# A change to a kernel

A Trainium2 kernel in Tile. Each change is traced through the code before it is run; then its result is given, and at the end why.

## The inputs

From the reference program:

~~~python
D_MODEL = 2048
BATCH = 1
SEQ = 256
DEPTH = 1
DEC_BATCH = 8
DEC_SEQ = 4
PAST_LEN = 1024
PAGE_SIZE = 128
MIX_DIM = D_MODEL
CONV_DIM = MIX_DIM // 2
ATTN_DIM = MIX_DIM - CONV_DIM
HEAD_DIM = 128
N_HEADS = ATTN_DIM // HEAD_DIM
CONV_W = 3
D_FF = 256 * ((8 * D_MODEL // 3 + 255) // 256)
PLE_DIM = 256
Q_BLOCK = 128
N_IN = 3 * CONV_DIM + 3 * ATTN_DIM + N_HEADS
EPS = 1e-6
SCALE = HEAD_DIM ** -0.5
kernel_name = "hymba_fox_shortconv_macaron_step"
_drawn_inputs = setup_inputs
def setup_inputs(seed: int = 0) -> dict:
    key = jax.random.key(seed)
    ks = jax.random.split(key, 32)
    n_pages = PAST_LEN // PAGE_SIZE
    n_used = DEC_BATCH * n_pages
    n_pool = n_used + max(1, n_used // 4)
    nrm = jax.random.normal
    f32 = jnp.float32
    page_table = jax.random.permutation(ks[0], n_pool)[:n_used].reshape(DEC_BATCH, n_pages).astype(jnp.int32)
    def gain(k, n):
        return 1.0 + 0.05 * nrm(k, (DEPTH, n), f32)
    return {
        "x_prompt": nrm(ks[1], (BATCH, SEQ, D_MODEL), f32),
        "x_sample": nrm(ks[2], (DEC_BATCH, DEC_SEQ, D_MODEL), f32),
        "p_prompt": nrm(ks[3], (DEPTH, BATCH, SEQ, PLE_DIM), f32),
        "p_sample": nrm(ks[4], (DEPTH, DEC_BATCH, DEC_SEQ, PLE_DIM), f32),
        "cache_k": nrm(ks[5], (DEPTH, n_pool, PAGE_SIZE, N_HEADS, HEAD_DIM), f32),
        "cache_v": nrm(ks[6], (DEPTH, n_pool, PAGE_SIZE, N_HEADS, HEAD_DIM), f32),
        "cache_logf": jax.nn.log_sigmoid(2.0 + nrm(ks[7], (DEPTH, n_pool, PAGE_SIZE, N_HEADS), f32)),
        "state_conv": nrm(ks[8], (DEPTH, DEC_BATCH, CONV_W - 1, CONV_DIM), f32),
        "page_table": page_table,
        "norm_ffn1": gain(ks[9], D_MODEL),
        "w_ffn1_gate": nrm(ks[10], (DEPTH, D_MODEL, D_FF), f32) * D_MODEL ** -0.5,
        "w_ffn1_up": nrm(ks[11], (DEPTH, D_MODEL, D_FF), f32) * D_MODEL ** -0.5,
        "w_ffn1_down": nrm(ks[12], (DEPTH, D_FF, D_MODEL), f32) * D_FF ** -0.5,
        "norm_mix": gain(ks[13], D_MODEL),
        "w_in": nrm(ks[14], (DEPTH, D_MODEL, N_IN), f32) * D_MODEL ** -0.5,
        "b_f": 2.0 + 0.5 * nrm(ks[15], (DEPTH, N_HEADS), f32),
        "conv_w": nrm(ks[16], (DEPTH, CONV_W, CONV_DIM), f32) * CONV_W ** -0.5,
        "norm_conv_out": gain(ks[17], CONV_DIM),
        "norm_attn_out": gain(ks[18], ATTN_DIM),
        "w_out": nrm(ks[19], (DEPTH, MIX_DIM, D_MODEL), f32) * MIX_DIM ** -0.5,
        "norm_ffn2": gain(ks[20], D_MODEL),
        "w_ffn2_gate": nrm(ks[21], (DEPTH, D_MODEL, D_FF), f32) * D_MODEL ** -0.5,
        "w_ffn2_up": nrm(ks[22], (DEPTH, D_MODEL, D_FF), f32) * D_MODEL ** -0.5,
        "w_ffn2_down": nrm(ks[23], (DEPTH, D_FF, D_MODEL), f32) * D_FF ** -0.5,
        "norm_ple": gain(ks[24], D_MODEL),
        "w_ple_gate": nrm(ks[25], (DEPTH, D_MODEL, D_MODEL), f32) * D_MODEL ** -0.5,
        "w_ple_proj": nrm(ks[26], (DEPTH, PLE_DIM, D_MODEL), f32) * PLE_DIM ** -0.5,
        "norm_final": 1.0 + 0.05 * nrm(ks[27], (D_MODEL,), f32),
    }
def setup_inputs(seed=0):
    import zlib
    import numpy as np
    out = dict(_drawn_inputs(seed))
    spreads = {}
    factors = {'norm_ffn2': 4.126, 'norm_ple': 8.0}
    for name, (base, spread) in spreads.items():
        noise = np.random.default_rng([zlib.crc32(name.encode()), seed]).standard_normal(out[name].shape)
        drawn = base * np.exp(spread * noise) if base else spread * noise
        out[name] = __import__('jax').numpy.asarray(drawn.astype(out[name].dtype))
    for name, factor in factors.items():
        out[name] = (out[name] * factor).astype(out[name].dtype)
    return out
~~~

## The kernel

This version passes the check below. Parts that the changes do not touch are left out, as marked.

~~~python
from contextlib import ExitStack
import numpy as np
import concourse.bass as bass
import concourse.tile as tile
from concourse import mybir
F32 = mybir.dt.float32
F32R = mybir.dt.float32r
I32 = mybir.dt.int32
AF = mybir.ActivationFunctionType
ALU = mybir.AluOpType
AX = mybir.AxisListType
PSUM = bass.MemoryType.PSUM
DRAM = bass.MemoryType.DRAM
P = 128
D = 2048
KT = D // P
SEQ = 256
DB = 8
DT = 4
NS = DB * DT
NT = SEQ + NS
DFF = 5632
NH = 8
CB = 8
PAGES = 8
PLE = 256
EPS = 1e-6
SCALE = P ** -0.5
NEG = -1e30
UE = 2 + SEQ + DB * 6
# ... lines 31 to 36 stand in the diff
    b, h, t = rows // 32, rows % 32 // 4, rows % 4
    parts = []
    def put(name, a):
        a = np.asarray(a, np.float32)
        full = np.zeros((P, a.shape[1]), np.float32)
        full[: a.shape[0]] = a
        at = sum(x.shape[1] for x in parts)
        CONST_COLS[name] = (a.shape[0], at, at + a.shape[1])
# ... lines 45 to 47 left out
    put("meancol", np.full((P, 1), 1.0 / D))
# ... lines 49 to 57 left out
    pb, pg = np.arange(64) // PAGES, np.arange(64) % PAGES
# ... lines 59 to 62 left out
def build(nc, tc, ctx, A, O):
    def pool(name, bufs=1, to=ctx, **k):
        return to.enter_context(tc.tile_pool(name=name, bufs=bufs, reuse_waits="tile", **k))
    v, s, g, pe, sy = nc.vector, nc.scalar, nc.gpsimd, nc.tensor, nc.sync
    cst = pool("cst")
    xp = pool("xp")
    rawp = pool("rawp", RAW)
    wsp = pool("wsp", HALVES)
    drp = pool("drp", space=DRAM)
    ps = pool("ps", 1, space=PSUM)
    def bank(tag, bufs):
# ... lines 74 to 80 stand in the diff
        n = names[spare["at"] % len(names)]
        return bank(n, dict(spare["tags"])[n])
    cols = A["consts"].shape[1]
    C = cst.tile([P, cols], F32, name="consts")
    h = cst.tile([P, KT, NT], F32, name="h")
    def const(name):
        r, a, b = CONST_COLS[name]
        return C[:r, a:b]
    ident = const("ident")
    gT = cst.tile([P, 120], F32, name="gT")
    G = {}
    def load_gains(names, at, eng):
        rows = sum(A[n].shape[0] for n in names) // P
        t = W["xs" if at == 0 else "f1"][0].tile([rows, P], F32, name=f"gn{at}", bufs=1)
        r = 0
        for name in names:
            n = A[name].shape[0] // P
            d = eng.dma_start(t[r:r + n, :], A[name].rearrange("(k p) -> k p", p=P))
            if eng is sy:
                tc.keep_in_program_order(d)
            G[name] = at + r
            r += n
        return t, at
    def turn_gains(t, at):
# ... lines 105 to 107 left out
        v.tensor_copy(gT[:, at:at + r], b[:, :r])
# ... lines 109 to 111 left out
    bf = cst.tile([NH, 1], F32, name="bf")
    wf = cst.tile([P, KT, NH], F32, name="wf")
    pidx = cst.tile([64, 1], I32, name="pidx")
    ptb = cst.tile([P, 64], I32, name="ptb")
    idx = cst.tile([P, 64], I32, name="idx")
    def small_loads():
        for to, src in ((bf, A["b_f"].rearrange("(h o) -> h o", o=1)),
                        (wf, A["w_in"][:, 6144:6152].rearrange("(k p) c -> p k c", p=P)),
                        (pidx, A["page_table"].rearrange("b (g o) -> (b g) o", o=1)),
                        (ptb, A["page_table"].rearrange("b g -> (b g)").partition_broadcast(P))):
            tc.keep_in_program_order(sy.dma_start(to, src))
        v.tensor_scalar(idx, ptb, float(P), const("iota"), ALU.mult, ALU.add)
    rs = cst.tile([P, NT], F32, name="rs")
    acc = cst.tile([P, NT], F32, name="acc")
    acc2 = cst.tile([P, NT], F32, name="acc2")
    ones = const("ones")
    diag = cst.tile([P, NT], F32, name="diag")
    n0, n1, n2 = (cst.tile([P, 3], F32, name=f"n{i}") for i in range(3))
    v.memset(n0, 1.0)
    def inv_rms(squares, width):
        m = ktbank()
        for j in range(2):
            pe.matmul(m[:, j:j + 1], squares[:, j * P:j * P + P], const("meancol"), start=True, stop=True)
        pe.matmul(m[:NS, 2:3], squares[:, SEQ:], const("meancol"), start=True, stop=True)
        v.tensor_scalar(n0[:, 0:2], m[:, 0:2], float(D // width), EPS, ALU.mult, ALU.add)
        v.tensor_scalar(n0[:NS, 2:3], m[:NS, 2:3], float(D // width), EPS, ALU.mult, ALU.add)
        s.activation(n1, n0, AF.Sqrt)
        v.reciprocal(n2, n1)
        v.scalar_tensor_tensor(n1, n2, -0.5, n0, ALU.mult, ALU.mult)
        v.tensor_tensor(n1, n1, n2, ALU.mult)
        v.scalar_tensor_tensor(n2, n1, 1.5, n2, ALU.add, ALU.mult)
        return n2
# ... lines 144 to 150 stand in the diff
        for j, n in enumerate((P, P, NS)):
            c = slice(j * P, j * P + n)
            v.tensor_scalar(diag[:n, c], ident[:n, :n], r[:n, j:j + 1], None, ALU.mult)
            pe.matmul(b[:, c], ones[:n, :P], diag[:n, c], start=True, stop=True)
        v.tensor_copy(out, b[:, :NT])
# ... lines 156 to 159 left out
    def new_x():
        X["hi"] = xp.tile([P, KT, NT], F32R, name="xh", tag="xh")
        X["lo"] = xp.tile([P, KT, NT], F32R, name="xl", tag="xl")
# ... lines 163 to 175 stand in the diff
    def load_upto(n):
        while state["loaded"] < min(n, len(items)):
            it = items[state["loaded"]]
            if it["kind"] == "w":
                t = rawp.tile([P, it["nk"], 256], F32, name="wraw", tag="raw")
                d = sy.dma_start(t, it["src"].rearrange("(k p) c -> p k c", p=P))
                if state["used"] < 24:
                    tc.keep_in_program_order(d)
            else:
                t = rawp.tile([P, NH * P], F32, name="page", tag="raw")
                g.indirect_dma_start(out=t, out_offset=None, in_=it["src"],
# ... lines 187 to 200 left out
            it["parts"][j] = (hi, lo)
            state["split"] += 1
    def weight(src, k0, nk, c0):
# ... lines 204 to 210 stand in the diff
        for ci, ks in enumerate(chunks):
# ... lines 212 to 218 stand in the diff
                for b in range(2):
                    o = st["ps"][b][:, :NT]
                    for j, k in enumerate(ks):
                        hi, lo = it["parts"][j // 2 * 2]
                        w = slice(b * P, b * P + P)
                        xh, xl = act(k_of(k))
                        f = ci == 0 and j == 0
                        l = last and j == len(ks) - 1
                        pe.matmul(o, hi[:, j % 2, w], xh, start=f, stop=False)
                        pe.matmul(o, hi[:, j % 2, w], xl, start=False, stop=False)
                        pe.matmul(o, lo[:, j % 2, w], xh, start=False, stop=l)
# ... lines 230 to 236 stand in the diff
            out.append(([it], fn))
        return out
    def run_steps():
        for its, _ in steps:
            items.extend(its)
            for it in its:
                if it["kind"] == "w":
                    halves.extend((it, j) for j in range(0, it["nk"], 2))
        for its, fn in steps:
# ... lines 246 to 248 left out
    def do(fn):
        steps.append(([], fn))
    deferred = []
    def defer(fn, chunks=1):
        deferred.append((state["chunk"] + chunks, fn))
    def run_deferred(force=False):
        due = [d for d in deferred if force or d[0] <= state["chunk"]]
        for d in due:
            deferred.remove(d)
        for _, fn in due:
# ... lines 259 to 265 stand in the diff
        for gi, grp in enumerate(groups):
            def start():
                H["hi"] = work().tile([P, 8, NT], F32R, name="hh", tag="hh", bufs=2)
                H["lo"] = work().tile([P, 8, NT], F32R, name="hl", tag="hl", bufs=2)
            do(start)
            for pi, pr in enumerate(grp):
                sg = {}
                def gate(b, o, sg=sg):
                    w = work()
                    t = w.tile([P, NT], F32, name="tg", tag="tg", bufs=2)
                    v.tensor_tensor(t, o, rs, ALU.mult)
                    u = w.tile([P, NT], F32, name="sg", tag="sg", bufs=2)
                    s.activation(u, t, AF.Silu)
                    r = w.tile([P, NT], F32, name="sr", tag="sr", bufs=3)
                    g.tensor_tensor(r, u, rs, ALU.mult)
                    sg[b] = r
                def up(b, o, sg=sg, pi=pi):
                    t = work().tile([P, NT], F32, name="hd", tag="hd", bufs=2)
                    v.tensor_tensor(t, o, sg[b], ALU.mult)
# ... lines 285 to 291 stand in the diff
            lastg = gi == len(groups) - 1
            for ob in range(KT // 2):
                def down(b, o, ob=ob, lastg=lastg):
                    k = 2 * ob + b
                    v.scalar_tensor_tensor(h[:, k, :], o, 0.5, h[:, k, :], ALU.mult, ALU.add)
                    if lastg:
                        if k == 0:
                            new_x()
# ... lines 300 to 306 stand in the diff
        W[name] = (pool(name, to=st, side=side), st)
    def closed(name):
        W.pop(name)[1].close()
    def x_load(c):
        xs = W["xs"][0]
        cs = slice(c * 256, c * 256 + 256)
        xa = xs.tile([P, 2, 256], F32, name="xa", tag="xa", bufs=8)
        xb = xs.tile([NS, 256], F32, name="xb", tag="xb", bufs=8)
        tc.keep_in_program_order(sy.dma_start(xa, A["x_prompt"][:, cs].rearrange("(j p) c -> p j c", p=P)))
        tc.keep_in_program_order(sy.dma_start(xb, A["x_sample"][:, cs]))
# ... lines 317 to 326 left out
    def x_squares(c):
        for k in range(4 * c, 4 * c + 4):
            squares(k, W["xs"][0])
# ... lines 330 to 336 stand in the diff
            x_turn(k)
    def first(i, c):
        run = steps[i][1]
        def fn():
            if c == 0:
                turns(0)
# ... lines 343 to 348 stand in the diff
            if c < 3:
                x_squares(c)
        steps[i] = (steps[i][0], fn)
    for c in range(4):
        first(2 + c, c)
    def later_loads():
        t = load_gains(["norm_mix", "norm_ffn2", "norm_ple", "norm_final", "norm_conv_out", "norm_attn_out", "conv_w"], 16, sy)
        small_loads()
        defer(lambda: turn_gains(*t), 20)
    steps.insert(14, ([], lambda: closed("xs")))
    steps.insert(60, ([], later_loads))
    warm = cst.tile([P, 1], F32, name="warm")
    v.memset(warm, 1.0)
    s.activation(warm, warm, AF.Sqrt)
    a, b = CONST_COLS["ident"][1:]
    s.dma_start(C[:, a:b], A["consts"][:, a:b])
    g1 = load_gains(["norm_ffn1"], 0, s)
    for its, _ in steps[2:6]:
        items.extend(its)
# ... lines 368 to 373 left out
    tc.keep_in_program_order(sy.dma_start(C[:, b:], A["consts"][:, b:]))
    turn_gains(*g1)
    M = {}
    q, k_, za, zc = [None] * NH, [None] * NH, [None] * NH, [None] * CB
    def ttile(i, dt, name):
        return W["tq"][0].tile([P, NT], dt, name=name, tag=f"t{i}")
    FS = drp.tile([DB, NH, PAGES, P], F32, name="FS")
    FP = drp.tile([NH, SEQ], F32, name="FP")
    def fsplit():
        fp = W["fp"][0]
        wfh = fp.tile([P, KT, NH], F32R, name="wfh")
        wfl = fp.tile([P, KT, NH], F32R, name="wfl")
        s.activation(wfh, wf, AF.Copy)
        v.tensor_tensor(wfl, wf, wfh.bitcast(F32), ALU.subtract)
        wh = fp.tile([P, KT, P], F32R, name="wh")
        wl = fp.tile([P, KT, P], F32R, name="wl")
        v.tensor_copy(wh.rearrange("p k (r c) -> p k r c", c=NH), wfh.bitcast(F32).unsqueeze(2).to_broadcast([P, KT, 16, NH]))
        v.tensor_copy(wl.rearrange("p k (r c) -> p k r c", c=NH), wfl.bitcast(F32).unsqueeze(2).to_broadcast([P, KT, 16, NH]))
        M["wf"] = wh, wl
    def fgate():
        fp = W["fp"][0]
        wh, wl = M["wf"]
        fps = mmbank()
        for k in range(KT):
            xh, xl = xact(k)
            pe.matmul(fps[:, :NT], wh[:, k, :], xh, start=k == 0, stop=False)
            pe.matmul(fps[:, :NT], wh[:, k, :], xl, start=False, stop=False)
            pe.matmul(fps[:, :NT], wl[:, k, :], xh, start=False, stop=k == KT - 1)
# ... lines 402 to 404 left out
        v.tensor_tensor(z, fps[:NH, :NT], rs[:NH, :], ALU.mult)
        v.tensor_scalar(z, z, bf, None, ALU.add)
        v.scalar_tensor_tensor(a, z, -1.0, z, ALU.mult, ALU.max)
        s.activation(e, a, AF.Exp, scale=-1.0)
        v.tensor_scalar(u, e, 1.0, None, ALU.add)
# ... lines 410 to 414 left out
        v.tensor_tensor(L, L, e, ALU.add)
# ... lines 416 to 419 left out
        v.tensor_tensor_scan(FT, ones[:NH, :SEQ], lf[:, :SEQ], 0.0, ALU.mult, ALU.add)
        g.dma_start(FP, FT)
        defer(lambda: f_natural(lf, FT), 4)
    def f_past():
        fp = W["fp"][0]
        lp = fp.tile([64, P, NH], F32, name="lp")
        g.indirect_dma_start(out=lp.rearrange("p t h -> p (t h)"), out_offset=None, in_=A["cache_logf"],
                             in_offset=bass.IndirectOffsetOnAxis(ap=pidx[:, 0:1], axis=0))
        cum = fp.tile([64, NH, P], F32, name="cum")
        for i in range(NH):
            v.tensor_tensor_scan(cum[:, i, :], ones[:64, :P], lp[:, :, i], 0.0, ALU.mult, ALU.add)
# ... lines 431 to 433 left out
        def prefix():
# ... lines 435 to 438 left out
            for i in range(NH):
                v.tensor_scalar(cum[:, i, :], cum[:, i, :], pre[:, i:i + 1], None, ALU.add)
            for b in range(DB):
                g.dma_start(FS[b].rearrange("h g t -> g h t"), cum[b * PAGES:(b + 1) * PAGES])
        defer(prefix, 2)
    def f_natural(lf, FT):
        fp = W["fp"][0]
        np_ = ktbank()
        nat = cst.tile([P, 40], F32, name="nat")
# ... lines 448 to 456 left out
        def f_new():
# ... lines 458 to 462 left out
            defer(lambda: f_turn(Fn))
        def f_turn(Fn):
# ... lines 465 to 468 left out
            defer(lambda: f_rows(FnT))
        def f_rows(FnT):
# ... lines 471 to 475 left out
            for gi in range(2):
                nb = cst.tile([P, NS], F32, name=f"nbias{gi}")
# ... lines 478 to 480 left out
                fq = cst.tile([P, 1], F32, name=f"fq{gi}")
                v.tensor_reduce(fq, d, AX.X, ALU.add)
                M["newbias"].append(nb)
                M["Fq"].append(fq)
        defer(f_new)
    def qk_evac(dst, base, scale, name):
        def fn(i):
            def evac(b, o):
                hh = 2 * i + b
                t = ttile(base + hh, F32, name)
                if scale is None:
                    v.tensor_tensor(t, o, rs, ALU.mult)
                else:
                    v.scalar_tensor_tensor(t, o, scale, rs, ALU.mult, ALU.mult)
                dst[hh] = t
            return evac
        return fn
    def natural(dst_prompt, dst_sample, src):
        t = ktbank()
        pe.transpose(t[:, 0:P], src[:, 0:P], ident)
        pe.transpose(t[:, P:2 * P], src[:, P:2 * P], ident)
        pe.transpose(t[:NS, 2 * P:3 * P], src[:, SEQ:], ident)
        v.tensor_copy(dst_prompt, t[:, :2 * P].rearrange("p (j c) -> p j c", c=P))
        v.tensor_copy(dst_sample, t[:NS, 2 * P:3 * P])
    def k_out(i):
        kp = W["kp"][0]
        kn = kp.tile([P, 2, 256], F32, name="kn", tag="kn", bufs=2)
        ks = kp.tile([NS, 256], F32, name="kns", tag="kns", bufs=2)
        for b in range(2):
            natural(kn[:, :, b * P:b * P + P], ks[:, b * P:b * P + P], k_[2 * i + b])
        c = slice(i * 256, i * 256 + 256)
        g.dma_start(O["k_prompt"][:, c].rearrange("(j p) c -> p j c", p=P), kn)
        g.dma_start(O["k_sample"][:, c], ks)
# ... lines 514 to 520 stand in the diff
                natural(M["vn"][:, :, c], M["vs"][:, c], t)
                if b == 1:
                    c = slice(i * 256, i * 256 + 256)
                    g.dma_start(O["v_prompt"][:, c].rearrange("(j p) c -> p j c", p=P), M["vn"][:, :, c])
                    g.dma_start(O["v_sample"][:, c], M["vs"][:, c])
            defer(out)
        return evac
    def qpad(gi):
        M.setdefault("qp", {})
        for b in range(4):
            t = W["tq"][0].tile([P, NH, 32], F32, name=f"qp{gi}{b}", tag=f"t{24 + 4 * gi + b}")
            g.memset(t, 0.0)
            M["qp"][gi, b] = t
        for hh in range(NH):
# ... lines 535 to 537 left out
    def wide(slot, name):
        return W["mix"][0].tile([P, 9 * P], F32, name=name, tag=f"wide{slot}")
    def fb_load(gi):
        t = wide("ac"[gi], f"Fb{gi}")
        g.dma_start(t[:, :PAGES * P], bass.AP(tensor=FS.tensor, offset=FS.offset + gi * 4 * NH * PAGES * P,
                                              ap=[[PAGES * P, 32], [0, 4], [1, PAGES * P]]))
        M["Fb", gi] = t
        M["s", gi] = wide("ba"[gi], f"s{gi}")[:, :PAGES * P + NS]
    def k_round(gi, r):
        its = [page(A["cache_k"], (4 * gi + b) * PAGES + r) for b in range(4)]
        def fn():
            sc = bank("sc", 1)
            kTs = {}
            def turn(hh):
                t = ktbank()
                for b in range(4):
                    pe.transpose(t[:, b * P:b * P + P], its[b]["tile"][:, hh * P:hh * P + P], ident)
                kT = W["kp"][0].tile([P, 512], F32, name="kT", tag="kT", bufs=4)
                if hh % 2:
# ... lines 557 to 560 left out
            def score(hh):
                for b in range(4):
                    pe.matmul(sc[32 * b:32 * b + 32, :P], M["qp"][gi, b][:, hh, :], kTs[hh][:, b * P:b * P + P],
# ... lines 564 to 568 left out
            def finish():
# ... lines 570 to 572 left out
                v.scalar_tensor_tensor(M["s", gi][:, c], sc[:, :P], M["Fq"][gi], M["Fb", gi][:, c], ALU.add, ALU.subtract)
            defer(finish, 0)
        return (its, fn)
    def new_scores(gi):
        sc = ktbank()
        for hh in range(NH):
            for b in range(4):
                pe.matmul(sc[32 * b:32 * b + 32, :NS], M["qp"][gi, b][:, hh, :], k_[hh][:, SEQ:],
                          start=hh == 0, stop=hh == NH - 1, tile_position=(0, 32 * b))
        v.scalar_tensor_tensor(M["s", gi][:, PAGES * P:], sc[:, :NS], M["Fq"][gi], M["newbias"][gi], ALU.add, ALU.add)
    def softmax(gi):
        mx = W["mix"][0]
        x = M["s", gi]
        nm = mx.tile([P, 1], F32, name=f"nm{gi}")
        sm = mx.tile([P, 1], F32, name=f"sm{gi}")
        v.tensor_reduce(nm, x, AX.X, ALU.max, negate=True)
        s.activation(x, x, AF.Exp, bias=nm, accum_out=sm)
        ri = mx.tile([P, 1], F32, name=f"ri{gi}")
        v.reciprocal(ri, sm)
        M["hm", gi] = mx.tile([P, NH], F32, name=f"hm{gi}")
        v.tensor_scalar(M["hm", gi], const("headmask"), ri, None, ALU.mult)
    def probs_t(gi):
        pt = wide("cb"[gi], f"PT{gi}")
        x = M["s", gi]
        for j in range(2):
            t = ktbank()
            for i in range(4):
                c = (4 * j + i) * P
                pe.transpose(t[:, i * P:i * P + P], x[:, c:c + P], ident)
            v.tensor_copy(pt[:, j * 512:j * 512 + 512], t)
        t = ktbank()
        pe.transpose(t[:NS, :P], x[:, PAGES * P:], ident)
        v.tensor_copy(pt[:NS, 8 * P:], t[:NS, :P])
        M["PT", gi] = pt
    def v_round(gi, r):
        its = [page(A["cache_v"], (4 * gi + b) * PAGES + r) for b in range(4)]
        def fn():
            if r == 0:
                M["va", gi] = [bank("va", 2), bank("va", 2)]
            for e in range(2):
                for b in range(4):
                    pe.matmul(M["va", gi][e][32 * b:32 * b + 32, :], M["PT", gi][:, r * P + 32 * b:r * P + 32 * b + 32],
                              its[b]["tile"][:, e * 512:e * 512 + 512], start=r == 0, stop=False, tile_position=(0, 32 * b))
            if r == PAGES - 1:
                sample_out(gi)
        return (its, fn)
    def sample_out(gi):
        mx = W["mix"][0]
        for e in range(2):
            for b in range(4):
                pe.matmul(M["va", gi][e][32 * b:32 * b + 32, :], M["PT", gi][:NS, 8 * P + 32 * b:8 * P + 32 * b + 32],
                          M["vs"][:, e * 512:e * 512 + 512], start=False, stop=True, tile_position=(0, 32 * b))
        o = mx.tile([P, P], F32, name="so", tag="so", bufs=2)
        for hh in range(NH):
            src = M["va", gi][hh // 4][:, hh % 4 * P:hh % 4 * P + P]
            m = M["hm", gi][:, hh:hh + 1]
            if hh == 0:
                v.tensor_scalar(o, src, m, None, ALU.mult)
            else:
                v.scalar_tensor_tensor(o, src, m, o, ALU.mult, ALU.add)
        defer(lambda: sample_turn(gi, o))
    def sample_turn(gi, o):
        mx = W["mix"][0]
# ... lines 636 to 639 left out
        if gi == 1:
            for hh in range(NH):
                split(za[hh][0][:, SEQ:], za[hh][1][:, SEQ:], M["oS"][:, hh, :], gain("norm_attn_out", hh))
            sq = mx.tile([P, NH, NS], F32, name="sqS")
            s.activation(sq, M["oS"], AF.Square)
            v.tensor_reduce(acc[:, SEQ:], sq.rearrange("p h n -> p n h"), AX.X, ALU.add)
    def prompt_head(hh):
        w = W["vp"][0]
        bk = w.tile([P, SEQ], F32, name="bk", tag="bk", bufs=2)
        g.dma_start(bk, FP[hh, :].partition_broadcast(P))
        m = w.tile([P, 2, P], F32, name="pm", tag="pm", bufs=1)
        g.tensor_tensor(m[:, 0, :], const("tri"), bk[:, 0:P], ALU.subtract)
        g.tensor_tensor(m[:, 1, :], const("tri"), bk[:, P:], ALU.subtract)
# ... lines 653 to 658 stand in the diff
    def prompt_soft(hh, bk, m, sp, x):
        w = W["vp"][0]
        f0, f1 = M["nat"][:, 16 + hh:17 + hh], M["nat"][:, 24 + hh:25 + hh]
        v.scalar_tensor_tensor(x[:, 0:P], sp[:, 0:P], f0, m[:, 0, :], ALU.add, ALU.add)
        v.scalar_tensor_tensor(x[:, P:2 * P], sp[:, P:2 * P], f1, bk[:, 0:P], ALU.add, ALU.subtract)
        v.scalar_tensor_tensor(x[:, 2 * P:], sp[:, 2 * P:3 * P], f1, m[:, 1, :], ALU.add, ALU.add)
        st = w.tile([P, 6], F32, name="pst", tag="pst", bufs=2)
        for j, c in enumerate((slice(0, P), slice(P, 3 * P))):
            v.tensor_reduce(st[:, j:j + 1], x[:, c], AX.X, ALU.max, negate=True)
            s.activation(x[:, c], x[:, c], AF.Exp, bias=st[:, j:j + 1], accum_out=st[:, 2 + j:3 + j])
        v.reciprocal(st[:, 4:6], st[:, 2:4])
        for j, c in enumerate((slice(0, P), slice(P, 3 * P))):
            v.tensor_scalar(x[:, c], x[:, c], st[:, 4 + j:5 + j], None, ALU.mult)
    def prompt_turn(hh, x):
        w = W["vp"][0]
# ... lines 674 to 676 left out
        pT = w.tile([P, 3 * P], F32, name="pT", tag="pT", bufs=1)
        s.activation(pT, t[:, :3 * P], AF.Copy)
        defer(lambda: prompt_values(hh, pT))
    def prompt_values(hh, pT):
        w = W["vp"][0]
        o = ktbank()
# ... lines 683 to 689 stand in the diff
        else:
            sq = w.tile([P, NT], F32, name="sq", tag="sq", bufs=2)
            s.activation(sq[:, :SEQ], o[:, :SEQ], AF.Square)
            g.tensor_tensor(acc[:, :SEQ], acc[:, :SEQ], sq[:, :SEQ], ALU.add)
    def state_in():
        t = W["fp"][0].tile([16, CB * P], F32, name="stn")
        g.dma_start(t, A["state_conv"])
        b = ktbank()
        for i in range(CB):
            pe.transpose(b[:, 16 * i:16 * i + 16], t[:, i * P:i * P + P], ident[:16, :16])
        M["st"] = cst.tile([P, CB, DB, 2], F32, name="st")
        v.tensor_copy(M["st"].rearrange("p i b t -> p (i b t)"), b[:, :CB * 16])
    def conv_pair(i):
        u = {}
        def cevac(b, o):
            t = W["vp"][0].tile([P, NT], F32, name="tC", tag="tC", bufs=2)
            v.tensor_tensor(t, o, rs, ALU.mult)
            g.tensor_tensor(t, t, rs, ALU.mult)
            u["c", b] = t
        def hevac(b, o):
            w = W["vp"][0]
            i8 = 2 * i + b
            ue = w.tile([P, UE], F32, name="ue", tag="ue", bufs=2)
            us = ue[:, 2 + SEQ:].rearrange("p (b t) -> p b t", t=6)
            g.memset(ue[:, 0:2], 0.0)
            g.tensor_copy(us[:, :, 0:2], M["st"][:, i8])
# ... lines 716 to 718 left out
            y = w.tile([P, UE - 2], F32, name="cy", tag="cy", bufs=2)
            s.activation(y, ue[:, 0:UE - 2], AF.Copy, scale=gain("conv_w", i8))
            v.scalar_tensor_tensor(y, ue[:, 1:UE - 1], gain("conv_w", 8 + i8), y, ALU.mult, ALU.add)
            v.scalar_tensor_tensor(y, ue[:, 2:UE], gain("conv_w", 16 + i8), y, ALU.mult, ALU.add)
            u["y", b] = y
            uc = w.tile([P, 18], F32, name="uc", tag="uc", bufs=3)
            v.tensor_copy(uc[:, 0:2], ue[:, SEQ:SEQ + 2])
            v.tensor_copy(uc[:, 2:18].rearrange("p (b t) -> p b t", t=2), us[:, :, 4:6])
            defer(lambda: conv_out(b, uc), 2)
        def conv_out(b, uc):
            w = W["vp"][0]
            t = ktbank()
            pe.transpose(t[:18, :P], uc, ident)
            if b == 0:
                u["n"] = w.tile([18, 256], F32, name="cn", tag="cn", bufs=1)
# ... lines 734 to 738 left out
        def bevac(b, o):
            w = W["vp"][0]
            i8 = 2 * i + b
            t = w.tile([P, NT], F32, name="tB", tag="tB", bufs=3)
            v.tensor_tensor(t, o, rs, ALU.mult)
            y = u["y", b]
            e = v if i8 >= CB - 2 else g
# ... lines 746 to 749 left out
            zc[i8] = (ttile(16 + i8, F32R, f"zch{i8}"), ttile(24 + i8, F32R, f"zcl{i8}"))
            split(zc[i8][0], zc[i8][1], t, gain("norm_conv_out", i8))
            if i8 == 0:
                s.activation(acc2, t, AF.Square)
            else:
                sq = w.tile([P, NT], F32, name="sq", tag="sq", bufs=2)
                s.activation(sq, t, AF.Square)
                e.tensor_tensor(acc2, acc2, sq, ALU.add)
        ks = list(range(KT))
        return (pair(A["w_in"], 1024 + i * 256, ks, xact, cevac) + pair(A["w_in"], 2048 + i * 256, ks, xact, hevac)
                + pair(A["w_in"], i * 256, ks, xact, bevac))
    def mix_start():
        opened("tq")
        opened("fp")
        fsplit()
    def kv_start():
        closed("fp")
        opened("mix")
        mx = W["mix"][0]
# ... lines 769 to 771 left out
        opened("kp")
# ... lines 773 to 775 left out
    def between(fill, marks):
        for i, f in enumerate(fill + [None]):
            for m in marks.get(i, []):
                steps.append(m if isinstance(m, tuple) else ([], m))
            if f is not None:
                steps.append(f)
    ks = list(range(KT))
    win = A["w_in"]
    do(mix_start)
# ... lines 785 to 806 stand in the diff
        at(4 * i + 4, lambda i=i: defer(lambda: k_out(i)))
    at(13, lambda: fb_load(1))
    for r in range(PAGES):
# ... lines 810 to 852 stand in the diff
    do(mix_end)
    ffn(A["w_ffn2_gate"], A["w_ffn2_up"], A["w_ffn2_down"], "norm_ple", lambda: W["f2"][0])
    E = {}
    def ple_start():
        closed("f2")
        opened("pl")
        w = W["pl"][0]
        pa = w.tile([P, 2, PLE], F32, name="pa")
        pb = w.tile([NS, PLE], F32, name="pb")
        g.dma_start(pa, A["p_prompt"].rearrange("(j p) c -> p j c", p=P))
        g.dma_start(pb, A["p_sample"])
# ... lines 864 to 873 left out
        E["yn"] = w.tile([P, 2, D], F32, name="yn")
        E["ys"] = w.tile([NS, D], F32, name="ys")
    def ple_pair(i):
        sg = {}
        def gate(b, o):
            w = W["pl"][0]
            t = w.tile([P, NT], F32, name="tg", tag="tg", bufs=2)
# ... lines 881 to 886 stand in the diff
            w = W["pl"][0]
            v.tensor_tensor(sg[b], o, sg[b], ALU.mult)
            v.tensor_tensor(h[:, k, :], h[:, k, :], sg[b], ALU.add)
# ... lines 890 to 911 stand in the diff
            v.tensor_scalar(E["yn"][:, 0, c], E["yn"][:, 0, c], r[:, 0:1], None, ALU.mult)
            if i % 2:
                s.activation(E["yn"][:, 1, c], E["yn"][:, 1, c], AF.Copy, scale=r[:, 1:2])
# ... lines 915 to 920 left out
        closed("pl")
    do(finish)
    with (tc.manual_schedule(engines={mybir.EngineType.PE}) if MANUAL else ExitStack()):
        run_steps()
_INS = {
    "x_prompt": (SEQ, D), "x_sample": (NS, D), "p_prompt": (SEQ, PLE), "p_sample": (NS, PLE),
    "cache_k": (-1, NH * P), "cache_v": (-1, NH * P), "cache_logf": (-1, P * NH), "state_conv": (DB * 2, CB * P),
    "page_table": (DB, PAGES), "norm_ffn1": (D,), "w_ffn1_gate": (D, DFF), "w_ffn1_up": (D, DFF),
    "w_ffn1_down": (DFF, D), "norm_mix": (D,), "w_in": (D, 6152), "b_f": (NH,), "conv_w": (3 * CB * P,),
    "norm_conv_out": (CB * P,), "norm_attn_out": (NH * P,), "w_out": (D, D), "norm_ffn2": (D,),
    "w_ffn2_gate": (D, DFF), "w_ffn2_up": (D, DFF), "w_ffn2_down": (DFF, D), "norm_ple": (D,),
    "w_ple_gate": (D, D), "w_ple_proj": (PLE, D), "norm_final": (D,),
}
_OUTS = [
    ("y_prompt", (SEQ, D), (1, SEQ, D)), ("y_sample", (NS, D), (DB, DT, D)),
    ("k_prompt", (SEQ, NH * P), (1, 1, SEQ, NH, P)), ("v_prompt", (SEQ, NH * P), (1, 1, SEQ, NH, P)),
    ("logf_prompt", (SEQ, NH), (1, 1, SEQ, NH)), ("conv_prompt", (2, CB * P), (1, 1, 2, CB * P)),
    ("k_sample", (NS, NH * P), (1, DB, DT, NH, P)), ("v_sample", (NS, NH * P), (1, DB, DT, NH, P)),
    ("logf_sample", (NS, NH), (1, DB, DT, NH)), ("conv_sample", (DB * 2, CB * P), (1, DB, 2, CB * P)),
]
def kernel(**inputs):
# ... lines 942 to 946 left out
    arrays, A, O = {}, {}, {}
    host = {n: np.ascontiguousarray(np.asarray(inputs[n]).reshape(shape)) for n, shape in _INS.items()}
    host["consts"] = constants()
    for name, a in host.items():
        arrays[f"in_{name}_dram"] = a
        A[name] = nc.dram_tensor(f"in_{name}_dram", a.shape, _mybir.dt.from_np(a.dtype), kind="ExternalInput").ap()
    for i, (name, shape, _) in enumerate(_OUTS):
        O[name] = nc.dram_tensor(f"out_{i}_dram", shape, F32, kind="ExternalOutput").ap()
    with _tile.TileContext(nc) as tc, ExitStack() as ctx:
        build(nc, tc, ctx, A, O)
    r = _run(nc, [arrays], core_ids=[0])
    return tuple(r.results[0][f"out_{i}_dram"].reshape(shape) for i, (_, _, shape) in enumerate(_OUTS))
~~~

## The check

Each version is built for the chip and then run in the instruction-level simulator with its race detector on. The run must end, and the outputs must be finite and agree with the reference within bounds. A version can fail by a data race, a semaphore race, a deadlock, NaN or inf, wrong values, a read of memory that it has not written, or a refusal by the build. The simulator fills memory that was never written with NaN and refuses most reads of bytes that still belong to an earlier tile. Tile gives a tile its slot at its first write; tiles of one tag take their slots in the order in which the code first writes them, while other ready work may be reordered; a deadlock over slots is found when the kernel is built.

## Change 1, to the kernel above

~~~diff
--- before.py
+++ after.py
@@ -31,6 +31,7 @@
 RAW = 8
 HALVES = 5
 MANUAL = False
+VSTEP = 8
 CONST_COLS = {}
 def constants():
     rows = np.arange(P)
@@ -74,7 +75,7 @@
         return ps.tile([P, 512], F32, name=tag, tag=tag, bufs=bufs)
     def mmbank():
         return bank("mm", 3)
-    spare = {"tags": [("kt", 2), ("va", 2)], "at": 0}
+    spare = {"tags": [("kt", 2), ("sc", 1), ("mm", 3)], "at": 0}
     def ktbank():
         names = [n for n, c in spare["tags"] for _ in range(c)]
         spare["at"] += 1
@@ -144,7 +145,7 @@
     def norm_scale(out, squares, width, chunks):
         def sums():
             r = inv_rms(squares, width)
-            defer(lambda: spread(out, r))
+            defer(lambda: spread(out, r), 2)
         defer(sums, chunks)
     def spread(out, r):
         b = ktbank()
@@ -163,13 +164,13 @@
     def make_x(k, gname, work):
         split(X["hi"][:, k, :], X["lo"][:, k, :], h[:, k, :], gain(gname, k))
         squares(k, work)
-    def squares(k, work):
+    def squares(k, work, last_on_v=2):
         if k == 0:
             s.activation(acc, h[:, k, :], AF.Square)
         else:
             sq = work.tile([P, NT], F32, name="sq", tag="sq", bufs=2)
             s.activation(sq, h[:, k, :], AF.Square)
-            (v if k >= KT - 2 else g).tensor_tensor(acc, acc, sq, ALU.add)
+            (v if k >= KT - last_on_v else g).tensor_tensor(acc, acc, sq, ALU.add)
     steps = []
     items = []
     state = dict(loaded=0, split=0, used=0, halves_used=0, chunk=0)
@@ -204,7 +205,7 @@
         return dict(kind="w", src=src[k0 * P:(k0 + nk) * P, c0:c0 + 256], nk=nk, parts={})
     def page(src, j):
         return dict(kind="p", src=src, j=j)
-    def pair(src, c0, kts, act, evac, k_of=lambda k: k, late=False):
+    def pair(src, c0, kts, act, evac, k_of=lambda k: k, late=0):
         st = {}
         out = []
         chunks = [kts[i:i + 4] for i in range(0, len(kts), 4)]
@@ -212,7 +213,7 @@
             it = weight(src, ks[0], len(ks), c0)
             def fn(ci=ci, ks=ks, it=it):
                 if ci == 0:
-                    st["ps"] = [mmbank(), mmbank()]
+                    st["ps"] = [bank("va", 2) if late else mmbank() for _ in range(2)]
                 last = ci == len(chunks) - 1
                 split_upto(state["halves_used"] + HALVES)
                 state["chunk"] += 1
@@ -230,7 +231,7 @@
                     if b == 0:
                         run_deferred()
                     if last and late:
-                        defer(lambda b=b, o=o: evac(b, o))
+                        defer(lambda b=b, o=o: evac(b, o), late)
                     elif last:
                         evac(b, o)
                 state["halves_used"] += len(ks) // 2
@@ -259,7 +260,7 @@
             fn()
     def xact(k):
         return X["hi"][:, k, :], X["lo"][:, k, :]
-    def ffn(wg, wu, wd, nextgain, work, first=False):
+    def ffn(wg, wu, wd, nextgain, work):
         npairs = DFF // 256
         groups = [range(0, 3), range(3, 6)] + [range(p, p + 4) for p in range(6, npairs, 4)]
         H = {}
@@ -285,7 +286,7 @@
                     k = 2 * pi + b
                     s.activation(H["hi"][:, k, :], t, AF.Copy)
                     v.tensor_tensor(H["lo"][:, k, :], t, H["hi"][:, k, :].bitcast(F32), ALU.subtract)
-                steps.extend(pair(wg, pr * 256, list(range(KT)), xact, gate, late=first and pr == 0))
+                steps.extend(pair(wg, pr * 256, list(range(KT)), xact, gate, late=2 if pr == 0 else 0))
                 steps.extend(pair(wu, pr * 256, list(range(KT)), xact, up))
             k0 = grp[0] * 2
             nb = 2 * len(grp)
@@ -300,7 +301,7 @@
                         make_x(k, nextgain, work())
                 steps.extend(pair(wd, ob * 256, list(range(k0, k0 + nb)),
                                   lambda k: (H["hi"][:, k, :], H["lo"][:, k, :]), down, k_of=lambda k, k0=k0: k - k0))
-        do(lambda: norm_scale(rs, acc, D, 2))
+        do(lambda: norm_scale(rs, acc, D, 3))
     W = {}
     def opened(name, side="left"):
         st = ExitStack()
@@ -330,7 +331,7 @@
     new_x()
     opened("xs", "right")
     do(lambda: opened("f1"))
-    ffn(A["w_ffn1_gate"], A["w_ffn1_up"], A["w_ffn1_down"], "norm_mix", lambda: W["f1"][0], True)
+    ffn(A["w_ffn1_gate"], A["w_ffn1_up"], A["w_ffn1_down"], "norm_mix", lambda: W["f1"][0])
     do(lambda: closed("f1"))
     def turns(c):
         for k in range(4 * c, 4 * c + 4):
@@ -343,6 +344,7 @@
             if c < 3:
                 defer(lambda: turns(c + 1), 1)
             if c == 3:
+                spare["tags"] = [("kt", 2), ("sc", 1)]
                 x_squares(3)
                 norm_scale(rs, acc, D, 1)
             run()
@@ -514,7 +516,7 @@
     def v_evac(i):
         def evac(b, o):
             hh = 2 * i + b
-            t = W["kp"][0].tile([P, NT], F32, name="vt", tag="vt", bufs=2)
+            t = W["mix"][0].tile([P, NT], F32, name="vt", tag="vt", bufs=2)
             v.tensor_tensor(t, o, rs, ALU.mult)
             def out():
                 c = slice(hh * P, hh * P + P)
@@ -653,6 +655,7 @@
         sp = ktbank()
         pe.matmul(sp[:, 0:P], q[hh][:, 0:P], k_[hh][:, 0:P], start=True, stop=True)
         pe.matmul(sp[:, P:3 * P], q[hh][:, P:SEQ], k_[hh][:, 0:SEQ], start=True, stop=True)
+        za[hh] = (ttile(hh, F32R, f"zah{hh}"), ttile(8 + hh, F32R, f"zal{hh}"))
         x = w.tile([P, 3 * P], F32, name="px", tag="px", bufs=2)
         defer(lambda: prompt_soft(hh, bk, m, sp, x), 0)
         defer(lambda: prompt_turn(hh, x), 3)
@@ -683,7 +686,6 @@
         c = slice(hh * P, hh * P + P)
         pe.matmul(o[:, :SEQ], M["vn"][:, 0, c], pT[:, :SEQ], start=True, stop=False)
         pe.matmul(o[:, P:SEQ], M["vn"][:, 1, c], pT[:, SEQ:], start=False, stop=True)
-        za[hh] = (ttile(hh, F32R, f"zah{hh}"), ttile(8 + hh, F32R, f"zal{hh}"))
         split(za[hh][0][:, :SEQ], za[hh][1][:, :SEQ], o[:, :SEQ], gain("norm_attn_out", hh))
         if hh == 0:
             s.activation(acc[:, :SEQ], o[:, :SEQ], AF.Square)
@@ -785,22 +787,46 @@
     qe = qk_evac(q, 0, SCALE, "q")
     ke = qk_evac(k_, 8, None, "k")
     for i in range(4):
-        steps.extend(pair(win, 3072 + i * 256, ks, xact, qe(i)))
+        steps.extend(pair(win, 3072 + i * 256, ks, xact, qe(i), late=2 if i == 0 else 0))
         if i == 0:
+            do(f_past)
+        if i == 1:
             do(fgate)
-            do(f_past)
             do(state_in)
     do(lambda: run_deferred(True))
+    do(lambda: spare.update(tags=[("kt", 2), ("va", 2)]))
     do(kv_start)
     fill, marks = [], {}
     def at(i, *fns):
         marks.setdefault(i, []).extend(fns)
+    rsc = cst.tile([P, NT], F32, name="rsc")
+    def out_conv(ob):
+        def evac(b, o):
+            k = 2 * ob + b
+            t = W["vp"][0].tile([P, NT], F32, name="tB", tag="tB", bufs=3)
+            v.tensor_tensor(t, o, rsc, ALU.mult)
+            g.tensor_tensor(h[:, k, :], h[:, k, :], t, ALU.add)
+        return evac
+    def out_attn(ob):
+        def evac(b, o):
+            k = 2 * ob + b
+            w = W["vp"][0]
+            t = w.tile([P, NT], F32, name="tB", tag="tB", bufs=3)
+            v.tensor_tensor(t, o, rs, ALU.mult)
+            v.tensor_tensor(h[:, k, :], h[:, k, :], t, ALU.add)
+            if k == 0:
+                new_x()
+            make_x(k, "norm_ffn2", w)
+        return evac
     for i in range(4):
         fill += pair(win, 4096 + i * 256, ks, xact, ke(i))
-    for i in range(4):
+    for i in range(3):
         fill += pair(win, 5120 + i * 256, ks, xact, v_evac(i))
     for i in range(CB // 2):
         fill += conv_pair(i)
+    fill += pair(win, 5120 + 3 * 256, ks, xact, v_evac(3))
+    for ob in range(KT // 2):
+        fill += pair(A["w_out"], ob * 256, list(range(8)), lambda k: zc[k], out_conv(ob))
     for r in range(PAGES):
         at(1 + 3 * r // 2, k_round(0, r))
     for i in range(4):
@@ -810,43 +836,19 @@
         at(13 + 3 * r // 2, k_round(1, r))
     at(17, lambda: new_scores(0), lambda: new_scores(1), lambda: softmax(0))
     at(26, lambda: softmax(1), lambda: spare.update(tags=[("kt", 2), ("sc", 1)]), lambda: probs_t(0))
+    at(29, lambda: closed("kp"), lambda: opened("vp"))
     at(30, lambda: probs_t(1))
     for r in range(2 * PAGES):
-        at(27 + 7 * r // 2 - r // 8, v_round(r // PAGES, r % PAGES))
-    at(33, lambda: closed("kp"), lambda: opened("vp"))
+        at(27 + VSTEP * r // 2, v_round(r // PAGES, r % PAGES))
     for hh in range(NH):
-        at(35 + 5 * hh, lambda hh=hh: prompt_head(hh))
+        at(33 + 6 * hh if hh < 6 else 78 + 4 * (hh - 6), lambda hh=hh: prompt_head(hh))
+    at(76, lambda: norm_scale(rsc, acc2, CB * P, 2))
+    at(93, lambda: norm_scale(rs, acc, CB * P, 1))
     between(fill, marks)
-    rsa = cst.tile([P, NT], F32, name="rsa")
-    do(lambda: run_deferred(True))
-    do(lambda: spare.update(tags=[("kt", 2), ("va", 2)]))
-    do(lambda: norm_scale(rs, acc2, CB * P, 2))
-    def out_conv(ob):
-        def evac(b, o):
-            k = 2 * ob + b
-            t = W["vp"][0].tile([P, NT], F32, name="tB", tag="tB", bufs=3)
-            v.tensor_tensor(t, o, rs, ALU.mult)
-            g.tensor_tensor(h[:, k, :], h[:, k, :], t, ALU.add)
-        return evac
-    def out_attn(ob):
-        def evac(b, o):
-            k = 2 * ob + b
-            w = W["vp"][0]
-            t = w.tile([P, NT], F32, name="tB", tag="tB", bufs=3)
-            v.tensor_tensor(t, o, rsa, ALU.mult)
-            v.tensor_tensor(h[:, k, :], h[:, k, :], t, ALU.add)
-            if k == 0:
-                new_x()
-            make_x(k, "norm_ffn2", w)
-        return evac
-    for ob in range(KT // 2):
-        steps.extend(pair(A["w_out"], ob * 256, list(range(8)), lambda k: zc[k], out_conv(ob), late=ob == 0))
-        if ob == 0:
-            do(lambda: norm_scale(rsa, acc, CB * P, 3))
     for ob in range(KT // 2):
         steps.extend(pair(A["w_out"], ob * 256, list(range(8, 16)), lambda k: za[k - 8], out_attn(ob)))
     def mix_end():
-        norm_scale(rs, acc, D, 2)
+        norm_scale(rs, acc, D, 3)
         for n in ("vp", "mix", "tq"):
             closed(n)
         opened("f2")
@@ -881,6 +883,8 @@
             v.tensor_tensor(t, o, rs, ALU.mult)
             u = w.tile([P, NT], F32, name="sg", tag="sg", bufs=3)
             s.activation(u, t, AF.Sigmoid)
+            if i == KT // 2 - 1 and b == 1:
+                tc.keep_in_program_order(s.activation(warm, warm, AF.Sqrt))
             sg[b] = u
         def proj(b, o):
             k = 2 * i + b
@@ -890,22 +894,21 @@
             y = w.tile([P, NT], F32, name="yt", tag="yt", bufs=4)
             if k < KT - 2:
                 s.activation(y, h[:, k, :], AF.Copy, scale=gain("norm_final", k))
+                squares(k, w)
             else:
+                squares(k, w, 1)
                 v.tensor_scalar(y, h[:, k, :], gain("norm_final", k), None, ALU.mult)
-            squares(k, w)
-            if k == KT - 1:
-                s.activation(warm, warm, AF.Sqrt)
             c = slice(k * P, k * P + P)
             defer(lambda: natural(E["yn"][:, :, c], E["ys"][:, c], y), 2)
-        return (pair(A["w_ple_gate"], i * 256, ks, xact, gate)
+        return (pair(A["w_ple_gate"], i * 256, ks, xact, gate, late=1 if i == 0 else 0)
                 + pair(A["w_ple_proj"], i * 256, [0, 1], lambda k: (E["hi"][:, k, :], E["lo"][:, k, :]), proj))
     do(ple_start)
     for i in range(KT // 2):
         steps.extend(ple_pair(i))
     def finish():
         w = W["pl"][0]
+        r = inv_rms(acc, D)
         run_deferred(True)
-        r = inv_rms(acc, D)
         yp = O["y_prompt"].rearrange("(j p) c -> p j c", p=P)
         for i in range(4):
             c = slice(i * 512, i * 512 + 512)
~~~

### Trace

1. The diff, in order.
- `VSTEP = 8` is added.
- `spare` starts as kt 2, sc 1, mm 3. It becomes kt, sc at c == 3, and kt, va before `kv_start`.
- `spread` is deferred 2 chunks.
- `squares` gains `last_on_v`.
- `late` becomes a chunk count, and a late pair uses the "va" banks.
- `ffn` makes pair 0's gate late, and its closing `norm_scale` takes 3.
- `vt` moves from kp to mix.
- `za[hh]` tiles are created in `prompt_head`.
- The first q pair is late, and `f_past` goes ahead of `fgate`.
- `rsc` replaces `rsa`, and the `out_conv` pairs move into `fill`.
- v pair 3 moves behind the conv pairs.
- The marks for kp/vp, `v_round`, `prompt_head` and both `norm_scale` calls change. The forced `run_deferred` after `between` goes.
- PLE gets a late gate, moved Sqrt warms, and `inv_rms` before `run_deferred`.

2. PSUM banks: mm 3 + kt 2 + sc 1 + va 2 = 8, so the sum is unchanged. A late pair holds both va banks. During the first FFN and the q phase the spare list has no va, so no `ktbank` call competes there. Closed.

3. Does the first gate read `rs` before `spread` writes it? At c == 3 the chunk count is 3, and `norm_scale(..., 1)` makes `sums` due at 4. `run()` raises the count to 4 and calls `run_deferred` after b = 0. `sums` runs there and defers `spread` to 6. Only then are evac b = 0 and b = 1 deferred, also to 6. At chunk 6 the list order is spread, gate 0, gate 1. `up` follows at chunk 8. Closed.

4. Same question for q. With N chunks at the end of FFN1, `sums` is due at N+3 and `spread` at N+5. Pair q0 ends at N+4, so its evacs fall at N+6. The same counts hold after `mix_end`. Closed. The PLE gate has late=1: evac falls at N+5, due in the same call as `spread`. `spread` was deferred at N+3 and the gate at N+4, so `spread` is first in the list. Closed.

5. `fgate` now comes after q pair 1, at N+8. `f_natural` falls at N+12, then `f_new`, `f_turn` and `f_rows` at N+13 to N+15. The q pairs end at N+16, so fp is still open. The inner lines of `f_past` are left out; its printed reads are `A["cache_logf"]`, `pidx` and `ones`, none made by `fgate`. Closed on the printed lines.

6. `fill` indices, counted by hand.
- k pairs: 4 × 4 chunks, 0 to 15.
- v pairs 0 to 2: 16 to 27.
- conv pairs: 4 × 12, 28 to 75.
- v pair 3: 76 to 79.
- `out_conv`: 8 × 2, 80 to 95.

7. Pools. kp closes at mark 29. The last `k_round` is at 13 + 21 // 2 = 23, and the last `k_out` is deferred at mark 16. The first `cevac` is at fill 31, after vp opens at 29. v pair 3 evacuates at fill 79, and its `vt` lives in mix, which is open until `mix_end`. Closed. Space: mix grows by 2 × 1152 = 2304 bytes, while `rsc` replaces `rsa` at equal size. The total cannot be formed because pool lines are left out.

8. `rsc`: mark 76 comes after the last `bevac` at fill 75. `sums` falls at fill 77 and `spread` at 79. The first `out_conv` evac is at 81. Closed. `rs` is rewritten at fill 95 from mark 93; the last reader of the old value is `v_evac(3)` at 79, and the first reader of the new one is `out_attn` after 95. Closed.

9. `prompt_head(6)` at 78: soft at fill 78, turn at 80, values at 81. The v pair 3 `out` is deferred at fill 79 and runs at 80, so `M["vn"]` for head 6 is written before `prompt_values(6)`. Head 7 at mark 82 is later still. `za` tiles reuse tags t{hh} and t{8+hh} after the score matmuls read `q[hh]` and `k_[hh]`; `new_scores` read `k_` at mark 17. Closed.

10. Who else reads what v pair 3 writes? `natural(M["vn"][:, :, c], M["vs"][:, c], t)` is the printed writer of `M["vs"]`, with `c = slice(hh * P, hh * P + P)`. Pair i = 3 gives hh = 6 and 7, that is columns 768 to 1023, written in the deferred `out` at fill 80.

11. Another reader is `sample_out`: `M["vs"][:, e * 512:e * 512 + 512]` for e = 0 and 1. Its call is `if r == PAGES - 1: sample_out(gi)`. The marks are `27 + VSTEP * r // 2` = 27 + 4r.
- r = 0: mark 27, gi 0.
- r = 7: 27 + 28 = 55, gi 0, last page.
- r = 8: 59, gi 1.
- r = 15: 87, gi 1, last page.

So `sample_out(0)` is traced at mark 55 and `sample_out(1)` at 87.

12. Does `sample_out(0)` read only columns already written? For e = 1 it streams columns 512 to 1023 of all 32 rows. By mark 55 only v pairs 0 to 2 have been evacuated, the last at fill 27 with `out` at fill 28, covering columns 0 to 767. Columns 768 to 1023 have their printed write 25 chunks later. Before the change all four v pairs stood ahead of the conv pairs, at fill 16 to 31. Tile orders a read after writes traced earlier; a later write becomes the one that waits. So nothing fills these bytes first. The allocation of `M["vs"]` is among left-out lines, and no fill of it is printed.

13. `sample_out(1)` at mark 87 comes after fill 80, so group 1 is sound. Group 0's four matmuls with e = 1 read 256 unwritten columns on every schedule. The slot lies in mix, opened in `kv_start` where fp and earlier pools stood, so these bytes are either never written or an older tile's.

14. Remaining places. `inv_rms(acc, D)` in `finish` follows the last `squares`, since `proj` is not late, and the deferred `natural` calls do not write `acc`. The Sqrt on `warm` touches its own tile. `sample_turn(1)` runs at fill 87, before the `acc` sum at 93. All close.

15. Weighing: bank, pool and `rs` ordering hold on the printed lines. The fault is the moved v pair 3 against `sample_out(0)`: a read of `M["vs"]` columns 768 to 1023 before their write, certain in program order. The forecast is a stop on that read of unwritten or foreign bytes. NaN downstream would be the next consequence if the read were let through.

Verdict before the run: it reads memory that it has not written, or goes out of bounds (chance of passing: 4 in 100).

### Result

The version read memory that it had not written, or went out of bounds.

~~~text
RuntimeError: Attempt to read data for sbuf tensor vs_10942 (id: 1722) accessed memory that's potentially conflicting with
  - wl_10179 (line 391, 
~~~

## Trying a fix

Step 12 found this fault. The message's `vs_10942` is `M["vs"]`, read by `sample_out(0)` at mark 55; its columns 768 to 1023 still hold `wl_10179`, line 391, from the closed fp pool. The message is cut after that. The last page round of group 0 must follow fill 80.

~~~diff
--- before.py
+++ after.py
@@ -32,5 +32,4 @@
 HALVES = 5
 MANUAL = False
-VSTEP = 8
 CONST_COLS = {}
 def constants():
@@ -840,5 +839,5 @@
     at(30, lambda: probs_t(1))
     for r in range(2 * PAGES):
-        at(27 + VSTEP * r // 2, v_round(r // PAGES, r % PAGES))
+        at(27 + 54 * r // 7 if r < PAGES else 81 + 3 * (r - 7) // 2, v_round(r // PAGES, r % PAGES))
     for hh in range(NH):
         at(33 + 6 * hh if hh < 6 else 78 + 4 * (hh - 6), lambda hh=hh: prompt_head(hh))
~~~

Group 0 now ends at mark 81, after `out` at fill 80. Group 1 runs from 82 to 93, at the spacing of the `k_round` marks; `sample_turn(1)` precedes `sums` in the same deferred list at fill 93. The va banks still pass from group 0 to group 1 in order. Remaining risks are page slots among the weights, left-out lookahead lines and a fault beyond mark 55. Passing is likely. Chance of passing: 80 in 100.

The patched version passed the check.

The pass confirms that group 0's read at mark 81 follows the write in fill 80; it was not run on a chip. The patch cures the fault. It gives up `VSTEP` and the even spacing. "must follow fill 80" is too strong: v pair 3 could instead go back ahead of mark 55. The conv pairs would then end at fill 79, so the `sums` of mark 76 would have to move behind them, and the first `out_conv` evacuation, now at fill 81, would have to be put after the `spread` of `rsc`. The message names no columns; 768 to 1023 come from the code.

## Why change 1 failed

The rule that decides the case is that Tile makes a read wait only for writes traced before it, and a write traced later waits for the read instead. Before the change, all four v pairs stood ahead of the conv pairs, so every column of `M["vs"]` had its write traced before `sample_out` for either group. The message does not name the reading instruction; on the printed lines only the e = 1 matmuls of `sample_out(0)` read columns of `M["vs"]` ahead of their write, and the patch, which moves nothing but the page rounds, passed. A chip would be harmed: no write of the new tokens' V for heads 6 and 7 stands before the read for batches 0 to 3, so that part of the sample output would be computed from leftover bytes (not run).

The trace in hindsight. The forecast was right, by the true cause. Steps 10 to 13 decided it, and they hold, as do the fill ranges of step 6 and the deferral counts of steps 3 to 5, 8 and 9. Step 13 left open whether the bytes were "either never written or an older tile's"; the message settles it for the bytes that it reports: they overlap an older tile. Step 12's doubt about a left-out fill of `M["vs"]` is settled too, since none covered all the read bytes. Step 5 leaned on left-out lines of `f_past`, and step 7 could not form the space total; the patched version leaves both untouched and passed.

To carry over. When a producer pair is moved later in a list of interleaved steps, compute the step index of its deferred write and of every consumer's mark, group by group: here the second group's read was late enough and the first group's was not.
